# A change to a kernel

A Trainium2 kernel in raw Bass. Each change is traced through the code before it is run; then its result is given, and at the end why.

## The inputs

From the reference program:

~~~python
D_MODEL = 1024
BATCH = 1
SEQ = 512
DEPTH = 1
MLA_HEADS = 8
MLA_NOPE = 64
MLA_ROPE = 32
MLA_V = 64
MLA_QK = MLA_NOPE + MLA_ROPE
MLA_Q_RANK = 384
MLA_KV_RANK = 256
ROPE_THETA = 10000.0
NSA_HEADS = 8
NSA_KV_HEADS = 2
NSA_GROUP = NSA_HEADS // NSA_KV_HEADS
NSA_HEAD_DIM = 64
N_BRANCH = 3
CMP_BLOCK = 32
CMP_STRIDE = 16
CMP_HIDDEN = 128
SEL_BLOCK = 64
SEL_TOP_N = 16
WINDOW = 512
FORCE_SCORE = 1e4
REL_BUCKETS = 32
REL_MAX_DIST = 128
D_FF = 4 * D_MODEL
Q_BLOCK = 128
SEL_Q_BLOCK = 64
EPS = 1e-6
MLA_OUT = MLA_HEADS * MLA_V
NSA_OUT = NSA_HEADS * NSA_HEAD_DIM
MIX_WIDTH = MLA_OUT + NSA_OUT
IN_SPLIT_SIZES = (MLA_Q_RANK, MLA_KV_RANK, MLA_ROPE, NSA_HEADS * NSA_HEAD_DIM,
                  2 * N_BRANCH * NSA_KV_HEADS * NSA_HEAD_DIM, N_BRANCH * NSA_HEADS)
D_IN = sum(IN_SPLIT_SIZES)
kernel_name = "hymba_mla_nsa_hybrid_block"
_drawn_inputs = setup_inputs
def setup_inputs(seed: int = 0) -> dict:
    key = jax.random.key(seed)
    ks = jax.random.split(key, 21)
    L = DEPTH
    def nrm(k, shape, scale):
        return jax.random.normal(k, shape, jnp.float32) * scale
    def gain(k, shape):
        return 1.0 + 0.01 * jax.random.normal(k, shape, jnp.float32)
    return {
        "x": nrm(ks[0], (BATCH, SEQ, D_MODEL), 1.0),
        "ln1_g": gain(ks[1], (L, D_MODEL)),
        "w_in": nrm(ks[2], (L, D_MODEL, D_IN), D_MODEL ** -0.5),
        "mla_cq_norm_g": gain(ks[3], (L, MLA_Q_RANK)),
        "mla_ckv_norm_g": gain(ks[4], (L, MLA_KV_RANK)),
        "mla_w_uq": nrm(ks[5], (L, MLA_Q_RANK, MLA_HEADS * MLA_QK), MLA_Q_RANK ** -0.5),
        "mla_w_ukv": nrm(ks[6], (L, MLA_KV_RANK, MLA_HEADS * (MLA_NOPE + MLA_V)), MLA_KV_RANK ** -0.5),
        "mla_q_gain": gain(ks[7], (L, MLA_QK)),
        "mla_k_gain": gain(ks[8], (L, MLA_QK)),
        "nsa_q_gain": gain(ks[9], (L, NSA_HEAD_DIM)),
        "nsa_k_gain": gain(ks[10], (L, N_BRANCH, NSA_HEAD_DIM)),
        "nsa_cmp_pe": nrm(ks[11], (L, 2, CMP_BLOCK, NSA_HEAD_DIM), 0.1),
        "nsa_cmp_w1": nrm(ks[12], (L, 2, CMP_BLOCK * NSA_HEAD_DIM, CMP_HIDDEN), (CMP_BLOCK * NSA_HEAD_DIM) ** -0.5),
        "nsa_cmp_w2": nrm(ks[13], (L, 2, CMP_HIDDEN, NSA_HEAD_DIM), CMP_HIDDEN ** -0.5),
        "rel_bias": nrm(ks[14], (REL_BUCKETS, NSA_HEADS), 0.5),
        "grp_norm_mla": gain(ks[15], (L, MLA_OUT)),
        "grp_norm_nsa": gain(ks[16], (L, NSA_OUT)),
        "w_o": nrm(ks[17], (L, MIX_WIDTH, D_MODEL), MIX_WIDTH ** -0.5),
        "ln2_g": gain(ks[18], (L, D_MODEL)),
        "w_up": nrm(ks[19], (L, D_MODEL, D_FF), D_MODEL ** -0.5),
        "w_down": nrm(ks[20], (L, D_FF, D_MODEL), D_FF ** -0.5),
    }
def setup_inputs(seed=0):
    import zlib
    import numpy as np
    out = dict(_drawn_inputs(seed))
    spreads = {}
    factors = {'ln1_g': 4.749,
     'mla_cq_norm_g': 8.0,
     'mla_ckv_norm_g': 7.623,
     'mla_q_gain': 8.0,
     'mla_k_gain': 8.0,
     'nsa_q_gain': 8.0,
     'nsa_k_gain': 8.0,
     'grp_norm_mla': 8.0,
     'grp_norm_nsa': 8.0,
     'ln2_g': 7.643}
    for name, (base, spread) in spreads.items():
        noise = np.random.default_rng([zlib.crc32(name.encode()), seed]).standard_normal(out[name].shape)
        drawn = base * np.exp(spread * noise) if base else spread * noise
        out[name] = __import__('jax').numpy.asarray(drawn.astype(out[name].dtype))
    for name, factor in factors.items():
        out[name] = (out[name] * factor).astype(out[name].dtype)
    return out
~~~

## The kernel

This version passes the check below. Parts that the changes do not touch are left out, as marked.

~~~python
from contextlib import ExitStack
import concourse.bass as bass
import numpy as np
from concourse import mybir
F32 = mybir.dt.float32
F32R = mybir.dt.float32r
ALU = mybir.AluOpType
ACT = mybir.ActivationFunctionType
AX = mybir.AxisListType
P = 128
D_MODEL, SEQ, D_FF = 1024, 512, 4096
NT = SEQ // P
KD = D_MODEL // P
HEADS = 8
NOPE, ROPE, QK, VD = 64, 32, 96, 64
Q_RANK, KV_RANK = 384, 256
# ... lines 17 to 25 left out
IN_BLOCKS = {
# ... lines 27 to 30 left out
    "cmp": [(_KV, 256), (_KV + 768, 24)],
# ... lines 32 to 35 left out
def weight_pieces():
    out = []
    def add(what, count, width, split=True, first=0):
        out.extend((what, i, width, split) for i in range(first, count))
    add("cq", 4, 2 * BLOCK_COLS["cq"])
    add("ckv", 4, 2 * BLOCK_COLS["ckv"])
    add("uq", Q_RANK // P, HEADS * QK)
    add("nq", 2, 2 * BLOCK_COLS["nq"])
    add("ukv", KV_RANK // P, HEADS * (NOPE + VD))
    add("nq", 4, 2 * BLOCK_COLS["nq"], first=2)
    add("nkv", 4, 2 * BLOCK_COLS["nkv"])
    add("cmp", 4, 2 * BLOCK_COLS["cmp"])
    add("wo", 3, 1024)
    add("w1", 4, 1024, False)
    add("wo", 8, 1024, first=3)
    for half in range(2):
        add(("up", half), UP_HALF, 1024)
        for c in range(2):
            add(("down", half, c), UP_HALF // 2, 1024)
# ... lines 55 to 64 left out
class Signal:
# ... lines 66 to 68 left out
    def mark(self, key=0):
        self.count += self.step
        self.known[self.name, key] = self.count
        return self.sem, self.step
    def at(self, key=0):
        return self.sem, self.known.get((self.name, key), self.step)
UNITS = [("mla", t, h) for t in range(NT) for h in range(HEADS)]
N_MLA = len(UNITS)
for _b, _t in (("sel", 3), ("win", 3), ("sel", 2), ("win", 2), ("cmp", 3), ("sel", 1), ("cmp", 2), ("win", 1), ("cmp", 1),
               ("sel", 0), ("win", 0), ("cmp", 0)):
    UNITS += [(_b, _t, h) for h in range(1 if _b == "cmp" else HEADS)]
OUTS = list(dict.fromkeys(u[0:2] for u in UNITS))
# ... lines 81 to 83 left out
PARTS = [o for o in OUTS if o[0] in ("win", "cmp")]
# ... lines 85 to 94 left out
ROWS = [(b, t) for b in ("nkv", "cmp") for t in range(NT)]
# ... lines 96 to 105 left out
SQUARE_USERS = sorted([(n + 1, 0, key) for n, key in NORM_AT.items()] + [(n, 1, ("mix", 0, t)) for n, t in OT_HI.items()])
# ... lines 107 to 115 left out
DENSE += [("nkv", t) for t in range(NT)] + [("cmp", t) for t in range(NT)]
# ... lines 117 to 131 left out
SPLIT_AFTER, SPLIT_AT_UNIT = {}, {}
# ... lines 133 to 135 left out
for _m, _n in enumerate(SPLITS[RING:]):
# ... lines 137 to 140 left out
    if _what == "wo":
        SPLIT_AT_UNIT.setdefault(N_MLA + WO_SPLIT[PIECES[_n][1]], []).append(_n)
    elif _g == ("wo", 0, NT - 1, 1):
        SPLIT_AT_UNIT.setdefault(N_MLA + 58, []).append(_n)
    elif _g == ("nkv", NT - 1):
        SPLIT_AT_UNIT.setdefault(1 + unit_of(ROWS.index(_g), PIECES[SPLITS[_m]][1]), []).append(_n)
# ... lines 147 to 151 left out
def out_of(n):
    return OUTS.index(UNITS[n][0:2])
# ... lines 154 to 161 left out
def build(nc, a, out, known):
    with ExitStack() as ctx:
# ... lines 164 to 195 left out
        p_buf = place("p_buf", 2 * 512).rearrange("p (b n) -> p b n", b=2)
# ... lines 197 to 273 left out
        den, rden = stat(8 * 4), stat(8 * 4)
# ... lines 275 to 280 left out
        D, T, S, O = banks[0:2], banks[2:4], banks[4:6], banks[6:8]
# ... lines 282 to 295 left out
        squares, copied, turn_hi = signal("squares"), signal("copied"), signal("turn_hi")
        probs, relu_done, a_hi_done = signal("probs"), signal("relu_done"), signal("a_hi_done")
        ot_copied, ot_rest, normed = signal("ot_copied"), signal("ot_rest"), signal("normed")
        act_pt, exp_small = signal("act_pt"), signal("exp_small")
        summed, scaled, turn_lo = signal("summed"), signal("scaled"), signal("turn_lo")
        lows, dve_pt, o_used = signal("lows"), signal("dve_pt"), signal("o_used")
        mixed_last = signal("mixed_last")
        dve_step, x2_done, sq_done, a_lo_done = signal("dve_step"), signal("x2_done"), signal("sq_done"), signal("a_lo_done")
# ... lines 304 to 307 left out
        def bank_of(kind, key):
            return known.get(("bank", kind, key), 0)
# ... lines 310 to 314 left out
        def used_by(n):
            what, i, _, _ = PIECES[n]
            last = {"uq": Q_RANK // P, "ukv": KV_RANK // P, "wo": 2}.get(what, 4)
# ... lines 318 to 321 left out
            if i % last < last - 1:
# ... lines 323 to 326 left out
        def p_of(n):
            if n < N_MLA and n % 4 >= 2:
                return (p_near, p_mid, p_mid, p_far)[UNITS[n][1]][:, n % 4 - 2, :]
            return p_buf[:, n % 2, :]
        def p_last(n):
            return n - 4 if n < N_MLA + 2 else n - 2
        def pt_of(n):
            if n >= N_MLA:
                return pt_buf[:, n % 2, :]
            return pt_half[:, n % 4, :] if UNITS[n][1] < 2 else pt_far[:, n % 4, :]
# ... lines 337 to 350 left out
        def _(sp):
# ... lines 352 to 354 left out
            for n, (what, i, width, split) in enumerate(PIECES):
# ... lines 356 to 360 left out
                if n == X_AGAIN:
                    sp.wait_ge(*scaled.at(("nq", 0)))
                    sp.wait_ge(*mixed.at(N_MLA - 1))
                    sp.wait_ge(*scores.at(UNITS.index(("win", NT - 1, HEADS - 1))))
# ... lines 365 to 377 left out
        def _(pool):
# ... lines 379 to 382 left out
            def rsqrt(key, out_, in_, width, after=None):
                pool.tensor_scalar(in_, in_, 1.0 / width, EPS, ALU.mult, ALU.add).then_inc(*pool_step.mark(("ms", key)))
# ... lines 385 to 388 left out
            for t in range(NT):
                pool.wait_ge(*squares.at(("ln1", t)))
                rsqrt(("ln1", t), rs_ln[:, t:t + 1], ss_ln[:, t:t + 1], D_MODEL)
            pool.dma_start(onehot, a["onehot"]).then_inc(*onehot_in.mark("table"))
            pool.wait_ge(*consts_in.at())
            pool.tensor_scalar(const("g_q"), const("g_q"), -float(QK) ** -0.5, 1.0, ALU.mult, ALU.mult).then_inc(*pool_step.mark("gq"))
            pool.tensor_scalar(const("g_nq"), const("g_nq"), -float(HD) ** -0.5, 1.0, ALU.mult, ALU.mult).then_inc(*pool_step.mark("gnq"))
            pool.wait_ge(*pool_step.at("gq"))
            for name, tab in (("g_q", tab_q), ("g_k", tab_k)):
                g = const(name)
                for n, lo, hi in ((0, 0, NOPE), (NOPE, NOPE, QK), (QK, NOPE + 16, QK), (QK + 16, NOPE, NOPE + 16)):
                    w = hi - lo
                    gain = g[:, lo:hi].unsqueeze(1).to_broadcast([P, NT, w])
                    if n == 0:
                        ins = pool.tensor_scalar(tab[:, :, 0:w], gain, 1.0, 1.0, ALU.mult, ALU.mult)
                    else:
                        ins = pool.tensor_tensor(tab[:, :, n:n + w], gain, rope[:, :, n - NOPE:n - NOPE + w], ALU.mult)
                ins.then_inc(*pool_step.mark(name))
            for c, (b, width) in enumerate((("cq", Q_RANK), ("ckv", KV_RANK))):
                for t in range(NT):
                    pool.wait_ge(*squares.at((b, t)))
                    rsqrt((b, t), rs_c[:, c * NT + t:c * NT + t + 1], ss_c[:, c * NT + t:c * NT + t + 1], width)
            for t in range(NT):
                ins = pool.tensor_scalar(ss_kr[:, t:t + 1], ss_kr[:, t:t + 1], QK * EPS, 1.0, ALU.add, ALU.mult)
            ins.then_inc(*pool_step.mark("kr"))
            def head_rsqrt(name, t):
                b = t % 2
                ss, rs = ss_row[:, 8 * b:8 * b + 8], rs_row[:, 8 * b:8 * b + 8]
                pool.wait_ge(*summed.at((name, t)))
                pool.tensor_tensor(rs, ss, half_neg, ALU.pow).then_inc(*rsqrt_done.mark((name, t)))
            def rotate(name, t):
                tab = tab_q if name == "uq" else tab_k
                row = qk_row[:, t % 2, :].rearrange("p (h n) -> p h n", h=HEADS)
                fin = qk_out.rearrange("p (h n) -> p h n", h=HEADS)
                tmp = rope_t.rearrange("p (h n) -> p h n", h=HEADS)
                i = QK_ROWS.index((name, t))
                if i:
                    pool.wait_ge(*roped.at(QK_ROWS[i - 1]))
                pool.wait_ge(*scaled.at((name, t)))
                for lo, src in ((0, NOPE + 16), (16, NOPE)):
                    sin = tab[:, t, QK + lo:QK + lo + 16].unsqueeze(1).to_broadcast([P, HEADS, 16])
                    ins = pool.tensor_tensor(tmp[:, :, lo:lo + 16], row[:, :, src:src + 16], sin, ALU.mult)
                ins.then_inc(*pool_step.mark(("rot", name, t)))
                pool.wait_ge(*pool_step.at(("rot", name, t)))
                pool.wait_ge(*dve_step.at(("gain", name, t)))
                pool.tensor_tensor(fin[:, :, NOPE:QK], fin[:, :, NOPE:QK], tmp, ALU.add).then_inc(*roped.mark((name, t)))
            pool.wait_ge(*dve_step.at("vec3"))
            pool.dma_start(vec_dram, bias_vec).then_inc(*vec_out.mark())
            head_rsqrt(*QK_ROWS[0])
            for i, key in enumerate(QK_ROWS[:-2]):
                head_rsqrt(*QK_ROWS[i + 1])
                rotate(*key)
            head_rsqrt(*QK_ROWS[-1])
            pool.wait_ge(*vec_out.at())
            pool.wait_ge(*dense_done.at(("ukv", NT - 1, 1)))
            pool.dma_start(bias, bass.AP(vec_dram.tensor, 0, [[1, P], [VEC, HEADS], [1, SEQ]])).then_inc(*bias_in.mark())
            def norm_rsqrt(key):
                j = NORMS.index(key) % 2
                n = 8 if key[0] == "nq" else 4
                pool.wait_ge(*summed.at(key))
                rsqrt(key, rs_row[:, 8 * j:8 * j + n], ss_row[:, 8 * j:8 * j + n], HD)
            def weigh(n):
                kind, t, h = UNITS[n]
                p = p_of(n)[:, 0:(t + 1) * P]
                d = h + 8 * (out_of(n) % 4)
                pool.wait_ge(*dve_step.at(("rden", n)))
                pool.tensor_scalar(p, p, rden[:, d:d + 1], 1.0, ALU.mult, ALU.mult).then_inc(*normed.mark(n))
# ... lines 456 to 466 stand in the diff
                    ot_rsqrt(OT_RS[n])
            pool.wait_ge(*scores.at(N_MLA - 1))
            pool.memset(v_diag, 0.0)
            pool.memset(hid_v, 0.0)
            pool.memset(hid_k, 0.0)
            pool.memset(k_cmp, 0.0).then_inc(*pool_step.mark("zeros"))
            for h in range(HEADS):
                pool.dma_start(bias_ct[32 * (h % 4):32 * (h % 4) + 32, h // 4, :],
                               bass.AP(vec_dram.tensor, h * VEC + NEAR, [[CMP_STRIDE, NC], [1, SEQ]])
                               ).then_inc(*biasc_in.mark(h))
            def mix_row_of(g, t):
                pool.wait_ge(*squares.at(("mix", g, t)))
                at = g * NT + t
                rsqrt(("mix", g, t), rs_mix[:, at:at + 1], ss_mix[:, at:at + 1], 512)
                i = MIXES.index((g, t))
                if (g, t) == (1, 0):
                    return
                if i >= 2:
                    pool.wait_ge(*turned.at(("mix", *MIXES[i - 2])))
                pool.wait_ge(*rsqrt_done.at(("mix", g, t)))
                if i == 0:
                    pool.wait_ge(*dense_done.at(("wo", 0, 0, 1)))
                pool.tensor_scalar(mix_row[:, i % 2, :], o_nsa[:, t % 2, :], rs_mix[:, at:at + 1], 1.0, ALU.mult, ALU.mult).then_inc(*mix_done.mark((g, t)))
            def sum_branches(kind, t):
                if kind == "cmp":
                    pool.wait_ge(*o_summed.at(("win", t)))
                pool.wait_ge(*dve_step.at(("o", kind, t)))
                pool.tensor_tensor(o_nsa[:, t % 2, :], o_nsa[:, t % 2, :], raw_row[:, PARTS.index((kind, t)) % 2, :], ALU.add).then_inc(*o_summed.mark((kind, t)))
            pool.wait_ge(*pair_lo.at(("k", NT - 1)))
            pool.dma_start(gain_ln2, a["gain_ln2"]).then_inc(*gain2_in.mark())
            for n, t in OT_RS.items():
                if n > N_MLA:
                    ot_rsqrt(t)
            pool.wait_ge(*dve_step.at("kc_ss"))
            rsqrt("kc", kc_rs[0:64, :], kc_ss[0:64, :], HD)
            for t in (3, 2):
                sum_branches("win", t)
            for t in (3, 2):
                sum_branches("cmp", t)
                mix_row_of(1, t)
            for kind in ("win", "cmp"):
                sum_branches(kind, 1)
            def ln2_rsqrt(t):
                pool.wait_ge(*squares.at(("ln2", t)))
                rsqrt(("ln2", t), rs_ln[:, t:t + 1], ss_ln[:, t:t + 1], D_MODEL)
            mix_row_of(1, 1)
            ln2_rsqrt(3)
            ln2_rsqrt(2)
            mix_row_of(1, 0)
            ln2_rsqrt(1)
            ln2_rsqrt(0)
        @block.scalar
        def _(act):
            act.dma_start(ident, a["consts"][:, 0:P]).then_inc(*ident_in.mark())
            def split_hi(n):
                m, width = SPLIT_AT[n], PIECES[n][2]
                act.wait_ge(*raw_in[n % RAW].at(n))
                if m >= RING:
                    act.wait_ge(*used_by(SPLITS[m - RING]))
                if PIECES[n][0] == "wo":
                    act.wait_ge(*consts_in.at())
                    for j, gain in enumerate(group_gains(n)):
                        ins = act.activation(w_hi[:, m % RING, 512 * j:512 * j + 512], raw[:, n % RAW, 512 * j:512 * j + 512], ACT.Copy, scale=gain)
# ... lines 530 to 532 left out
            def after(group):
                for n in SPLIT_AFTER.get(group, ()):
                    split_hi(n)
            def to_hi(key, dst, cols, width):
                act.wait_ge(*turned.at(key))
                src = TD[bank_of("T", key)][:, 0:cols * width].rearrange("p (k s) -> p k s", k=cols)
                if key[0] == "mix":
                    src = backwards(src)
                act.activation(dst, src, ACT.Copy).then_inc(*turn_hi.mark(key))
            def ln1_square(t):
                act.wait_ge(*x_in[t].at())
                if t:
                    act.wait_ge(*squares.at(("ln1", t - 1)))
                act.activation(ln_sq, x[:, t, :], ACT.Square, accum_out=ss_ln[:, t:t + 1]).then_inc(*squares.mark(("ln1", t)))
# ... lines 547 to 557 left out
            def cq_out(t):
                key = ("cq", t)
                act.wait_ge(*dense_done.at(key))
                if t:
                    act.wait_ge(*squares.at(("cq", t - 1)))
                act.activation(square[:, 0:Q_RANK], latent_bank(t)[:, 0:Q_RANK], ACT.Square, accum_out=ss_c[:, t:t + 1]).then_inc(*squares.mark(key))
                act.activation(c_row[:, t, 0:Q_RANK], latent_bank(t)[:, 0:Q_RANK], ACT.Copy).then_inc(*copied.mark(key))
            def ckv_out(t):
# ... lines 566 to 568 left out
                act.wait_ge(*squares.at(("ckv", t - 1) if t else ("cq", NT - 1)))
                act.activation(square[:, KV_RANK:KV_RANK + ROPE], bank[:, KV_RANK:KV_RANK + ROPE], ACT.Square, accum_out=ss_kr[:, t:t + 1]).then_inc(*squares.mark(("kr", t)))
                act.activation(square[:, 0:KV_RANK], bank[:, 0:KV_RANK], ACT.Square, accum_out=ss_c[:, NT + t:NT + t + 1]).then_inc(*squares.mark(key))
# ... lines 572 to 605 left out
            for i, (name, t) in enumerate(QK_ROWS):
# ... lines 607 to 615 left out
                for c in range(2):
# ... lines 617 to 619 left out
                    act.activation(sq[:, 4 * c:4 * c + 4, :], src[c][:, :, 0:n], ACT.Square).then_inc(*squares.mark((name, t, c)))
# ... lines 621 to 627 left out
                for m in ROW_SPLITS.get(i, ()):
# ... lines 629 to 637 left out
            def exp_unit(n):
                kind, t, h = UNITS[n]
                nk = 2 * P if kind == "cmp" else (t + 1) * P
# ... lines 641 to 647 left out
                if kind == "cmp":
                    act.activation(p_of(n)[:, 0:nk], s_buf[:, n % 2, 0:nk], ACT.Exp, scale=-1.0).then_inc(*probs.mark(n))
                else:
                    m, d = (h + 8 * out_of(n)) % 16, h + 8 * (out_of(n) % 4)
                    act.activation(p_of(n)[:, 0:nk], s_buf[:, n % 2, 0:nk], ACT.Exp, scale=-1.0,
                                   bias=neg_max[:, m:m + 1], accum_out=den[:, d:d + 1]).then_inc(*probs.mark(n))
            def pt_out(n):
                kind, t, h = UNITS[n]
                nk = 2 * P if kind == "cmp" else (t + 1) * P
# ... lines 657 to 660 left out
            def compress_in(t):
                act.wait_ge(*dense_done.at(("cmp", t)))
                bank = D[bank_of("D", ("cmp", t))]
                act.wait_ge(*scaled.at(("nkv", NT - 2 + t // 2)))
                act.activation(raw_cmp[:, t, :], bank[:, 0:256], ACT.Copy).then_inc(*copied.mark(("raw", t)))
                act.activation(gates[:, t, :], bank[:, 256:280], ACT.Exp, scale=-1.0).then_inc(*copied.mark(("cmp", t)))
            def norm_in(key):
# ... lines 668 to 671 left out
                if b == "nq":
                    act.activation(square.rearrange("p (r n) -> p r n", r=4), n_q[:, :, t * P:(t + 1) * P], ACT.Square).then_inc(*squares.mark(key))
# ... lines 674 to 679 left out
                act.activation(two_b(square), src[:, :, 0, :], ACT.Square).then_inc(*squares.mark(key))
                act.activation(n_v[:, t, :, :], src[:, :, 1, :], ACT.Copy).then_inc(*copied.mark(("nv", t)))
                act.activation(two_b(raw_row[:, t % 2, :]), src[:, :, 0, :], ACT.Copy).then_inc(*copied.mark(key))
            def ot_out(t):
# ... lines 684 to 687 left out
                if square_before(("mix", 0, t)):
                    act.wait_ge(*summed.at(square_before(("mix", 0, t))))
                act.activation(square, O[t % 2], ACT.Square).then_inc(*squares.mark(("mix", 0, t)))
            def pair_his(n):
                if n in PAIR_KEYS:
                    t = PAIR_KEYS[n]
                    cols = slice(t * P, (t + 1) * P)
                    act.wait_ge(*dense_done.at(("cmp", t)))
# ... lines 696 to 700 left out
                if n in PAIR_QUERIES:
                    t = PAIR_QUERIES[n]
                    dst = q_pairs[t]
                    if n >= N_MLA:
                        act.wait_ge(*(scores.at(UNITS.index(("win", 2, HEADS - 1))) if t == 0 else mixed.at(N_MLA - 1)))
# ... lines 706 to 711 left out
            def mla_step(n):
# ... lines 713 to 719 left out
                for m in UNIT_SPLITS.get(n, ()):
# ... lines 721 to 727 left out
            def mix_square(g, t):
                i = MIXES.index((g, t))
                if i:
                    act.wait_ge(*squares.at(("mix", *MIXES[i - 1])))
                else:
                    act.wait_ge(*summed.at(SQUARE_USERS[-1]))
                act.activation(square, o_nsa[:, t % 2, :], ACT.Square, accum_out=ss_mix[:, g * NT + t:g * NT + t + 1]).then_inc(*squares.mark(("mix", g, t)))
            def ln_square(t):
                act.wait_ge(*x2_done.at((1, t, 1)))
                if t < NT - 1:
                    act.wait_ge(*squares.at(("ln2", t + 1)))
                act.activation(ln2_sq, x[:, t, :], ACT.Square, accum_out=ss_ln[:, t:t + 1]).then_inc(*squares.mark(("ln2", t)))
# ... lines 740 to 742 left out
            last = len(UNITS)
            for n in range(last + 6):
                if n - 4 >= 0 and n - 4 < N_MLA and (n - 4) % 2 == 0:
                    pt_out(n - 4)
                if n - 3 >= N_MLA and n - 3 < last and (n - 3) % 2 == 0:
                    pt_out(n - 3)
                if n - 1 >= 0 and n - 1 < last:
# ... lines 750 to 763 left out
                if done >= N_MLA and (done < last) and UNITS[done][0] == "cmp" and UNITS[done][1] > 0:
                    t = UNITS[done][1]
                    act.wait_ge(*o_summed.at(("cmp", t)))
                    mix_square(1, t)
                done = n - 10
                if done >= N_MLA and UNITS[done][0] == "cmp" and UNITS[done][1]:
                    t = UNITS[done][1]
                    to_hi(("mix", 1, t), act_hi[:, 4:8, t * P:(t + 1) * P], 4, P)
                for m in SPLIT_AT_UNIT.get(n, ()):
# ... lines 773 to 778 left out
            act.wait_ge(*o_used.at(("cmp", 0)))
            mix_square(1, 0)
            ln_square(1)
            to_hi(("mix", 1, 0), act_hi[:, 4:8, 0:P], 4, P)
# ... lines 783 to 801 left out
        def _(dve):
# ... lines 803 to 814 left out
            def after(group):
                for n in SPLIT_AFTER.get(group, ()):
                    split_lo(n)
            def to_lo(key, dst, hi, cols):
                dve.wait_ge(*turn_hi.at(key))
                src = TD[bank_of("T", key)][:, 0:cols * P].rearrange("p (k s) -> p k s", k=cols)
                if key[0] == "mix":
# ... lines 822 to 884 left out
            def head_sums(name, t):
                n = QK if name == "uq" else NOPE
                dve.wait_ge(*squares.at((name, t, 1)))
                ss = ss_row[:, 8 * (t % 2):8 * (t % 2) + 8]
                dve.tensor_reduce(ss, qk_sq[:, 0:HEADS * n].rearrange("p (h n) -> p h n", h=HEADS),
                                  AX.X, ALU.add).then_inc(*dve_step.mark(("ss", name, t)))
# ... lines 891 to 893 left out
                if name == "uq":
                    dve.tensor_scalar(ss, ss, 1.0 / QK, EPS, ALU.mult, ALU.add).then_inc(*summed.mark((name, t)))
                else:
                    dve.tensor_scalar(ss, ss, ss_kr[:, t:t + 1], 1.0 / QK, ALU.add, ALU.mult).then_inc(*summed.mark((name, t)))
# ... lines 898 to 919 left out
            for i, key in enumerate(QK_ROWS):
# ... lines 921 to 925 left out
                for m in ROW_SPLITS.get(i + 1, ())[0:2]:
# ... lines 927 to 929 left out
                for m in ROW_SPLITS.get(i + 1, ())[2:]:
                    split_lo(SPLITS[m])
            def low_unit(n):
                kind, t, h = UNITS[n]
# ... lines 934 to 936 left out
                if n >= 2:
                    dve.wait_ge(*probs.at(n - 2))
                if kind == "cmp":
                    s = s_buf[:, b, 0:256]
                    s3 = s.rearrange("p (h c) -> p h c", h=HEADS)
                    nm = neg_max[:, (8 * out_of(n)) % 16:(8 * out_of(n)) % 16 + 8]
                    dve.tensor_tensor(s.rearrange("p (g n) -> p g n", g=2), bank[:, 0:256].rearrange("p (g n) -> p g n", g=2),
                                      bias_c[:, t, :, :], ALU.add).then_inc(*dve_step.mark(("c0", t)))
                    dve.wait_ge(*dve_step.at(("c0", t)))
                    dve.tensor_reduce(nm, s3, AX.X, ALU.min).then_inc(*dve_step.mark(("c1", t)))
# ... lines 947 to 951 left out
                m = (h + 8 * out_of(n)) % 16
                other = const("mask")[:, SEQ - nk:] if kind == "mla" else bias[:, h, SEQ - nk:]
                dve.tensor_tensor_reduce(s_buf[:, b, 0:nk], bank[:, 0:nk], other, 1.0, LEAST, ALU.add, ALU.min,
                                         neg_max[:, m:m + 1]).then_inc(*lows.mark(n))
            def pt_out(n):
                kind, t, h = UNITS[n]
                nk = 2 * P if kind == "cmp" else (t + 1) * P
# ... lines 959 to 962 left out
            def out_row(kind, t):
                m = OUTS.index((kind, t))
                bank = O[m % 2].rearrange("p (h n) -> p h n", h=HEADS)
                d, r = den[:, 8 * (m % 4):8 * (m % 4) + 8], rden[:, 8 * (m % 4):8 * (m % 4) + 8]
                n = max(i for i, u in enumerate(UNITS) if u[0] == kind and u[1] == t)
                dve.wait_ge(*probs.at(n))
                if kind == "cmp":
                    dve.wait_ge(*dve_step.at(("den", t)))
# ... lines 971 to 974 left out
                j = ("cmp", "sel", "win").index(kind)
# ... lines 976 to 983 left out
                else:
# ... lines 985 to 991 left out
                    if t == 0:
                        dve.wait_ge(*dve_step.at(("o", kind, t)))
                        dve.wait_ge(*o_used.at(("sel" if kind == "win" else "win", t)))
                        dve.tensor_tensor(o_nsa[:, t % 2, :], o_nsa[:, t % 2, :], tmp, ALU.add).then_inc(*o_used.mark((kind, t)))
            def nsa_sum(key):
                j = NORMS.index(key) % 2
                n = 8 if key[0] == "nq" else 4
                dve.wait_ge(*squares.at(key))
                dve.tensor_reduce(ss_row[:, 8 * j:8 * j + n], square[:, 0:n * HD].rearrange("p (h n) -> p h n", h=n),
                                  AX.X, ALU.add).then_inc(*summed.mark(key))
# ... lines 1002 to 1018 left out
                    dve.wait_ge(*turned.at(NORMS[i - 2]))
                else:
                    dve.wait_ge(*roped.at(QK_ROWS[-1]))
                if b == "nq" and t == NT - 1:
                    dve.wait_ge(*turned.at((*QK_ROWS[-1], 1)))
                fin = o_nsa[:, j, :]
                if b == "nq":
                    gain = const("g_nq").unsqueeze(1).unsqueeze(1).to_broadcast([P, 2, 4, HD])
                    dve.tensor_tensor(fin.rearrange("p (r g n) -> p g r n", r=4, g=2), row.rearrange("p (g r) n -> p g r n", g=2),
                                      gain, ALU.mult).then_inc(*scaled.mark(key))
                else:
                    gain = const("g_nk")[:, HD:3 * HD].rearrange("p (b n) -> p b n", b=2).unsqueeze(2).to_broadcast([P, 2, 2, HD])
                    dve.tensor_tensor(fin[:, 0:256].rearrange("p (b g n) -> p b g n", b=2, g=2), row.rearrange("p (b g) n -> p b g n", b=2),
                                      gain, ALU.mult).then_inc(*scaled.mark(key))
            def nsa_turned(key):
                b, t = key
                k = 4 if b == "nq" else 2
                dve.wait_ge(*turned.at(key))
                dst = (n_q if b == "nq" else n_k)[:, :, t * P:(t + 1) * P]
                src = TD[bank_of("T", key)][:, 0:k * P].rearrange("p (k s) -> p k s", k=k)
                dve.tensor_copy(dst, backwards(src) if b == "nq" else src).then_inc(*dve_step.mark(("turned", key)))
            def gate_row(t):
                dve.wait_ge(*copied.at(("cmp", t)))
                g = gates[:, t, :]
                dve.tensor_scalar(g, g, 1.0, None, ALU.add).then_inc(*dve_step.mark(("g0", t)))
                dve.wait_ge(*dve_step.at(("g0", t)))
                dve.reciprocal(g, g).then_inc(*dve_step.mark(("g1", t)))
            def pair_los(n):
                if n - 1 in PAIR_KEYS:
                    t = PAIR_KEYS[n - 1]
                    cols = slice(t * P, (t + 1) * P)
                    dve.wait_ge(*pair_hi.at(("k", t)))
                    for g in range(2):
                        ps = slice(64 * g, 64 * g + 64)
                        for half in range(2):
                            ins = dve.tensor_tensor(act_lo[64 * half:64 * half + 64, 4 + g:8:2, cols], n_k[ps, :, cols],
                                                    act_hi[ps, 4 + g:8:2, cols].bitcast(F32), ALU.subtract)
                    ins.then_inc(*pair_lo.mark(("k", t)))
                if n - 1 in PAIR_QUERIES:
                    t = PAIR_QUERIES[n - 1]
                    dst = q_pairs[t]
                    cols = slice(t * P, (t + 1) * P)
                    dve.wait_ge(*pair_hi.at(("q", t)))
                    dve.tensor_tensor(dst[64:128, 0:4, :], n_q[0:64, :, cols], dst[0:64, 0:4, :].bitcast(F32), ALU.subtract)
                    dve.tensor_tensor(dst[64:128, 4:8, :], n_q[64:128, :, cols], dst[64:128, 4:8, :].bitcast(F32),
                                      ALU.subtract).then_inc(*pair_lo.mark(("q", t)))
            dve.wait_ge(*pool_step.at("gnq"))
            def mla_step(n):
                if n in HEADS_AT:
                    head_rows(*HEADS_AT[n])
                if n - 5 in NORM_AT:
                    nsa_turned(NORM_AT[n - 5])
                if n - 3 in NORM_AT:
                    nsa_row(NORM_AT[n - 3])
                if n - 1 in NORM_AT:
                    nsa_sum(NORM_AT[n - 1])
                if n - 1 in ROW_END[NT:]:
                    gate_row(ROW_END.index(n - 1) - NT)
                for m in UNIT_SPLITS.get(n, ()):
                    split_lo(SPLITS[m])
            def unit_den(n):
                d = UNITS[n][2] + 8 * (out_of(n) % 4)
                dve.wait_ge(*probs.at(n))
                dve.reciprocal(rden[:, d:d + 1], den[:, d:d + 1]).then_inc(*dve_step.mark(("rden", n)))
# ... lines 1083 to 1090 stand in the diff
                dve.tensor_reduce(ot_sum, by_token, AX.X, ALU.add).then_inc(*summed.mark(("mix", 0, t)))
            def ot_mean(t):
                dve.wait_ge(*turned.at(("ss", t)))
                dve.tensor_scalar(ss_mix[:, t:t + 1], O[t % 2][:, 0:1], 1.0 / 512, EPS, ALU.mult, ALU.add).then_inc(*dve_step.mark(("ms", t)))
            def low_taps(t):
                bank = TD[bank_of("T", ("taps", t))][:, 0:2 * P].rearrange("p (j s) -> p j s", j=2)
                lo = int(t == 0)
                for i in range(2):
                    dve.wait_ge(*copied.at(("taps", t, i)))
                    dve.tensor_copy(tap_planes[HD:P, 2 * i:2 * i + 2, t * P - 1 + lo:(t + 1) * P - 1],
                                    bank[HD * i:HD * i + HD, :, lo:]).then_inc(*dve_step.mark(("taps", t, i)))
            def mix_lows(g, t):
                at = (slice(None), slice(4 * g, 4 * g + 4), slice(t * P, (t + 1) * P))
                to_lo(("mix", g, t), act_lo[at], act_hi[at], 4)
            def compress(u):
                if u == KC_AT:
                    dve.wait_ge(*turned.at("kc"))
                    dve.tensor_copy(kc_row, S[1][0:64, TAIL:TAIL + HD]).then_inc(*dve_step.mark("kc0"))
                    dve.wait_ge(*dve_step.at("kc0"))
                    dve.tensor_tensor(kc_sq, kc_row, kc_row, ALU.mult).then_inc(*dve_step.mark("kc1"))
                    dve.wait_ge(*dve_step.at("kc1"))
                    dve.tensor_reduce(kc_ss[0:64, :], kc_sq, AX.X, ALU.add).then_inc(*dve_step.mark("kc_ss"))
                if u == VC_AT:
                    dve.wait_ge(*turned.at("vc"))
                    for h in range(4):
                        ps = slice(32 * h, 32 * h + 32)
                        dve.tensor_copy(v_diag[ps, :, HD * h:HD * h + HD],
                                        S[1][0:NC, TAIL:TAIL + 2 * HD].rearrange("p (g n) -> p g n", g=2)).then_inc(*dve_step.mark(("vd", h)))
                if u == KT_AT - 1:
                    dve.wait_ge(*rsqrt_done.at("kc"))
                    dve.scalar_tensor_tensor(kc_sq, kc_row, kc_rs[0:64, :], const("g_nk", 64)[:, 0:HD], ALU.mult, ALU.mult).then_inc(*dve_step.mark("kc2"))
                if u == KT_AT:
                    dve.wait_ge(*turned.at("kcT"))
                    dve.tensor_copy(k_cmp[0:64, 0:NC], S[1][0:64, TAIL:TAIL + NC]).then_inc(*dve_step.mark("k0"))
                    dve.tensor_copy(k_cmp[64:128, NC:2 * NC], S[1][0:64, TAIL + NC:TAIL + 2 * NC]).then_inc(*dve_step.mark("k_cmp"))
                if u in (1, 3, 5, 7):
                    low_taps(u // 2)
                if u == 4:
                    dve.wait_ge(*turned.at("gt"))
                    dve.tensor_copy(gate_t.rearrange("p (t s) -> p t s", t=NT),
                                    backwards(TD[bank_of("T", "gt")][0:24, :].rearrange("p (t s) -> p t s", t=NT))).then_inc(*dve_step.mark("gt"))
                if u == 6:
                    dve.wait_ge(*turned.at("gates"))
                    dve.tensor_copy(gates, TD[bank_of("T", "gates")][:, 0:NT * 24].rearrange("p (t n) -> p t n", t=NT)).then_inc(*dve_step.mark("gates"))
                if u in (8, 9):
                    g = u - 8
                    dve.wait_ge(*turned.at(("bc", g)))
                    dve.tensor_copy(bias_c[:, :, g, :], TD[bank_of("T", ("bc", g))].rearrange("p (t n) -> p t n", t=NT)).then_inc(*dve_step.mark(("bc", g)))
                if u == 9:
                    dve.wait_ge(*turned.at(("bc", 1)))
                    dve.tensor_copy(tap_planes[:, 4:6, 0:CMP_BLOCK:2], const("pe").rearrange("p (kv l) -> p kv l", kv=2)).then_inc(*dve_step.mark("pe_rows"))
                if u in (14, 18):
                    kv = (u - 14) // 4
                    dve.wait_ge(*turned.at(("hid", kv)))
                    bank = TD[bank_of("T", ("hid", kv))]
                    dve.tensor_copy(pe_col[:, kv:kv + 1], bank[:, 2 * N_CMP:2 * N_CMP + 1]).then_inc(*dve_step.mark(("pe", kv)))
                    dve.wait_ge(*dve_step.at(("pe", kv)))
                    dve.tensor_scalar(z_buf[:, 0, kv, :], bank[:, 0:2 * N_CMP], pe_col[:, kv:kv + 1], None, ALU.add).then_inc(*dve_step.mark(("z", kv)))
                if u in (16, 21):
                    kv = (u - 16) // 5
                    dve.wait_ge(*exp_small.at(kv))
                    e = z_buf[:, 1, kv, :]
                    dve.tensor_scalar(e, e, 1.0, None, ALU.add).then_inc(*dve_step.mark(("e1", kv)))
                    dve.wait_ge(*dve_step.at(("e1", kv)))
                    dve.reciprocal(z_buf[:, 2, kv, :], e).then_inc(*dve_step.mark(("e2", kv)))
                    dve.wait_ge(*dve_step.at(("e2", kv)))
                    z = z_buf[:, 0, kv, :].rearrange("p (g c) -> p g c", g=2)
                    r = z_buf[:, 2, kv, :].rearrange("p (g c) -> p g c", g=2)
                    if kv == 0:
                        dve.wait_ge(*pool_step.at("zeros"))
                        dve.tensor_tensor(hid_k.rearrange("p (g c) -> p g c", g=2)[:, :, 0:N_CMP], z, r, ALU.mult).then_inc(*dve_step.mark("hid_k"))
                    else:
                        dve.tensor_tensor(hid_v[:, :, 0:N_CMP], z, r, ALU.mult).then_inc(*dve_step.mark("hid_v"))
            def residual(g, t, c):
                dve.wait_ge(*dense_done.at(("wo", g, t, c)))
                xs = x[:, t, 512 * c:512 * c + 512]
                if g == 0:
                    dve.wait_ge(*x_back.at(NT - 1))
                    dve.wait_ge(*rsqrt_done.at(("mix", 0, t)))
                    dve.scalar_tensor_tensor(xs, D[bank_of("D", ("wo", g, t, c))], rs_mix[:, t:t + 1], xs,
                                             ALU.mult, ALU.add).then_inc(*x2_done.mark((g, t, c)))
                    return
                dve.wait_ge(*x2_done.at((0, t, c)))
                dve.tensor_tensor(xs, D[bank_of("D", ("wo", g, t, c))], xs, ALU.add).then_inc(*x2_done.mark((g, t, c)))
            last = len(UNITS)
            for n in range(last + 9):
                if n - 4 >= 0 and n - 4 < N_MLA and (n - 4) % 2 == 1:
                    pt_out(n - 4)
                if n - 3 >= N_MLA and n - 3 < last and (n - 3) % 2 == 1:
# ... lines 1180 to 1208 stand in the diff
                        residual(g, t, c)
                done = n - 11
                if done >= N_MLA and done < last and UNITS[done][0] == "cmp":
                    mix_lows(1, UNITS[done][1])
                for t in (3, 2):
                    if n - N_MLA == LN2_AT[t][1]:
                        dve.wait_ge(*gain2_in.at())
                        ln2_rows(t)
                    if n - N_MLA == LN2_AT[t][2]:
                        ln_lows(t, "ln2")
            dve.wait_ge(*rsqrt_done.at(("mix", 1, 0)))
            dve.wait_ge(*turned.at(("mix", 1, 2)))
            dve.tensor_scalar(mix_row[:, 1, :], o_nsa[:, 0, :], rs_mix[:, NT:NT + 1], None, ALU.mult).then_inc(*mixed_last.mark())
            ln2_rows(1)
            mix_lows(1, 0)
            ln_lows(1, "ln2")
            residual(1, 0, 0)
            after(("wo", 1, 0, 0))
            residual(1, 0, 1)
            ln2_rows(0)
            after(("wo", 1, 0, 1))
            ln_lows(0, "ln2")
            for half in range(2):
                for f in range(UP_HALF):
                    dve.wait_ge(*relu_done.at((half, f)))
                    if f >= 2 or half:
                        dve.wait_ge(*a_lo_done.at((half, f - 2) if f >= 2 else (0, UP_HALF - 2 + f)))
                    dve.tensor_tensor(sq_b[:, f % 2, :], relu_b[:, f % 2, :], relu_b[:, f % 2, :], ALU.mult).then_inc(*sq_done.mark((half, f)))
                    after(("up", half, f))
                    dve.wait_ge(*a_hi_done.at((half, f)))
                    dve.tensor_tensor(a_lo[:, f, :], sq_b[:, f % 2, :], a_hi[:, f, :].bitcast(F32), ALU.subtract).then_inc(*a_lo_done.mark((half, f)))
                for c in range(2):
                    for i in range(UP_HALF // 2):
                        after(("down", half, c, i))
                    for t in range(NT):
                        dve.wait_ge(*mixed.at(("down", half, c, t)))
                        xs = x[:, t, 512 * c:512 * c + 512]
                        if half:
                            dve.wait_ge(*x2_done.at(("part", c, t)))
                        done = y_done.mark((t, c)) if half else x2_done.mark(("part", c, t))
                        dve.tensor_tensor(xs, down_banks(half, c)[t], xs, ALU.add).then_inc(*done)
        @block.tensor
        def _(pe):
            bank_users = {"D": [], "T": []}
            def take(kind, key, freed_by):
                users = bank_users[kind]
                if len(users) >= 2:
                    sig, k = users[-2]
                    pe.wait_ge(*sig.at(k))
                known["bank", kind, key] = len(users) % 2
                users.append((sig_key := freed_by))
                return (D if kind == "D" else T)[(len(users) - 1) % 2]
            def three(dst, act_cols, n, w_cols, start, stop):
                a_h, a_l = act_cols
                w_h, w_l = w_cols
                pe.matmul(dst, a_h, w_h, start=start, stop=False)
                pe.matmul(dst, a_h, w_l, start=False, stop=False)
                return pe.matmul(dst, a_l, w_h, start=False, stop=stop)
            def piece(what, i):
                n = PIECE_AT[what, i]
                pe.wait_ge(*lo_done.at(n))
                m = SPLIT_AT[n] % RING
                return w_hi[:, m, :], w_lo[:, m, :]
            def used(ins, what, i):
# ... lines 1273 to 1414 left out
            def score_unit(n):
                kind, t, h = UNITS[n]
                nk = (t + 1) * P
                bank = S[n % 2]
                if n >= 2:
                    pe.wait_ge(*(dve_step.at(("c0", UNITS[n - 2][1])) if UNITS[n - 2][0] == "cmp" else lows.at(n - 2)))
# ... lines 1421 to 1429 left out
                elif kind == "cmp":
# ... lines 1431 to 1441 left out
            def turn_unit(n):
                kind, t, h = UNITS[n]
                pe.wait_ge(*(normed if kind == "mla" else probs).at(n))
                count = 2 if kind == "cmp" else t + 1
                turn(("p", n), [p_of(n)[:, j * P:(j + 1) * P] for j in range(count)], (act_pt if n % 2 == 0 else dve_pt, n))
            def mix_unit(n):
                kind, t, h = UNITS[n]
                m = out_of(n)
                bank = O[m % 2]
                pe.wait_ge(*(act_pt if n % 2 == 0 else dve_pt).at(n))
                if h == 0 or kind == "cmp":
                    k2, t2 = OUTS[m - 2]
                    pe.wait_ge(*(dve_step.at(("ms", t2)) if k2 == "mla" else o_used.at((k2, t2)) if k2 == "sel" else dve_step.at(("o", k2, t2))))
                if kind == "cmp":
# ... lines 1456 to 1462 left out
            def mix_pair(n):
                _, t, h = UNITS[n]
# ... lines 1465 to 1473 left out
            def ot_squares(t):
                pe.wait_ge(*summed.at(("mix", 0, t)))
# ... lines 1476 to 1498 left out
            def turn_mix(g, t):
                pe.wait_ge(*(mixed_last.at() if (g, t) == (1, 0) else mix_done.at((g, t))))
                turn(("mix", g, t), [mix_row[:, MIXES.index((g, t)) % 2, k * P:(k + 1) * P] for k in range(4)],
                     (turn_lo, ("mix", g, t)), kind="D")
            def compress(u):
                if u == 0:
                    pe.wait_ge(*copied.at(("cmp", NT - 1)))
# ... lines 1506 to 1521 left out
            def project_out(g, t, c, j):
                key = ("wo", g, t, c)
                if j == 0:
                    take("D", key, (x2_done, (g, t, c)))
                    pe.wait_ge(*(turn_lo.at(("mix", g, t)) if g else ot_rest.at(t)))
# ... lines 1527 to 1548 left out
            last = len(UNITS)
            for n in range(last + 10):
                if n == N_MLA:
                    pe.wait_ge(*dve_step.at(("turned", NORMS[-1])))
                if n < last:
                    if UNITS[n] == ("cmp", NT - 1, 0):
# ... lines 1555 to 1566 left out
                if n - 4 >= N_MLA and n - 4 < last:
# ... lines 1568 to 1570 left out
                if n - 2 >= N_MLA and n - 2 < last:
# ... lines 1572 to 1576 left out
                if n - 9 >= N_MLA and n - 9 < last and UNITS[n - 9][0] == "cmp":
                    turn_mix(1, UNITS[n - 9][1])
                for job in WO_AT.get(n - N_MLA, ()):
# ... lines 1580 to 1583 left out
                if n == last + 6:
# ... lines 1585 to 1692 left out
~~~

## The check

Each version is built for the chip and then run in the instruction-level simulator with its race detector on. The run must end, and the outputs must be finite and agree with the reference within bounds. A version can fail by a data race, a semaphore race, a deadlock, NaN or inf, wrong values, a read of memory that it has not written, or a refusal by the build. The simulator fills memory that was never written with NaN and refuses most reads of bytes that still belong to an earlier tile.

## Change 1, to the kernel above

~~~diff
--- before.py
+++ after.py
@@ -456,11 +456,11 @@
             def ot_rsqrt(t):
                 pool.wait_ge(*dve_step.at(("ms", t)))
                 pool.tensor_tensor(rs_mix[:, t:t + 1], ss_mix[:, t:t + 1], half_neg[:, 0:1], ALU.pow).then_inc(*rsqrt_done.mark(("mix", 0, t)))
-            for n in range(N_MLA + 1):
+            for n in range(N_MLA + 2):
                 if n - 1 in HEADS_AT:
                     rotate(*HEADS_AT[n - 1])
-                if n >= 1:
-                    weigh(n - 1)
+                if n >= 2:
+                    weigh(n - 2)
                 if n - 2 in NORM_AT:
                     norm_rsqrt(NORM_AT[n - 2])
                 if n in OT_RS:
@@ -1083,8 +1083,8 @@
             def ot_low(t):
                 bank = O[t % 2].rearrange("p (c s) -> p c s", c=4)
                 dve.wait_ge(*ot_copied.at(t))
+                dve.wait_ge(*squares.at(("mix", 0, t)))
                 dve.tensor_tensor(ot_lo[t], backwards(bank), ot_hi[t].bitcast(F32), ALU.subtract).then_inc(*ot_rest.mark(t))
-                dve.wait_ge(*squares.at(("mix", 0, t)))
                 if t:
                     dve.wait_ge(*turned.at(("ss", t - 1)))
                 by_token = square.rearrange("p (c s) -> p s c", c=4)[:, ::-1, :]
@@ -1180,29 +1180,29 @@
                     pt_out(n - 3)
                 if n == N_MLA:
                     dve.wait_ge(*bias_in.at())
+                if n - 2 >= N_MLA and n - 2 < last and UNITS[n - 2][0] == "cmp":
+                    t, m = UNITS[n - 2][1], out_of(n - 2)
+                    dve.wait_ge(*probs.at(n - 2))
+                    dve.tensor_reduce(den[:, 8 * (m % 4):8 * (m % 4) + 8], p_buf[:, (n - 2) % 2, 0:256].rearrange("p (h c) -> p h c", h=HEADS),
+                                      AX.X, ALU.add).then_inc(*dve_step.mark(("den", t)))
                 if n < last:
                     low_unit(n)
                 compress(n - N_MLA)
                 pair_los(n)
                 if n < N_MLA:
                     mla_step(n)
-                if n >= 1 and n - 1 < N_MLA:
-                    unit_den(n - 1)
+                if n >= 2 and n - 2 < N_MLA:
+                    unit_den(n - 2)
                 if n in OT_LO:
                     ot_low(OT_LO[n])
                 if n in OT_MS:
                     ot_mean(OT_MS[n])
-                if n - 1 >= N_MLA and n - 1 < last and UNITS[n - 1][0] == "cmp":
-                    t, m = UNITS[n - 1][1], out_of(n - 1)
-                    dve.wait_ge(*probs.at(n - 1))
-                    dve.tensor_reduce(den[:, 8 * (m % 4):8 * (m % 4) + 8], p_buf[:, (n - 1) % 2, 0:256].rearrange("p (h c) -> p h c", h=HEADS),
-                                      AX.X, ALU.add).then_inc(*dve_step.mark(("den", t)))
                 done = n - 5
                 if done >= N_MLA and done < last:
                     kind, t, h = UNITS[done]
                     if kind == "cmp" or h == HEADS - 1:
                         out_row(kind, t)
-                for m in SPLIT_AT_UNIT.get(n, ()):
+                for m in SPLIT_AT_UNIT.get(n - 1, ()):
                     split_lo(m)
                 for g, t, c, j in WO_AT.get(n - N_MLA, ()):
                     if j:
~~~

### Trace

1. Diff, in order.
 - Pool loop: `range(N_MLA + 1)` becomes `range(N_MLA + 2)`, and `weigh(n - 1)` becomes `weigh(n - 2)`. Touches `rden`, the MLA p buffers, `normed`, and the other tests in that loop.
 - `ot_low`: the wait on `squares ("mix", 0, t)` moves above the subtraction that reads `O[t % 2]` and marks `ot_rest`.
 - DVE loop: the cmp `den` reduction of unit u moves from late in trip u+1 to before `low_unit` in trip u+2. It reads `p_buf[:, u % 2, 0:256]`.
 - `unit_den(n - 1)` becomes `unit_den(n - 2)`.
 - `SPLIT_AT_UNIT.get(n)` becomes `.get(n - 1)` on DVE only.

2. Trip counts. N_MLA = 4·8 = 32. The NSA list holds 4 sel and 4 win outputs of 8 units and 4 cmp units: 64 + 4 = 68, so `last` = 100. Old Pool trips 0..32 gave weigh 0..31; new trips 0..33 give weigh(0) at 2, weigh(15) at 17 and weigh(31) at 33. DVE runs n = 0..108. `unit_den` now gives unit 0 at 2, unit 15 at 17 and unit 31 at 33. Every `rden` mark has one reader in the same numbered trip, so no unit is lost or repeated.

3. Does the added Pool trip 33 run anything else? `HEADS_AT[32]` and `NORM_AT[31]` are now tested. DVE calls `head_rows` from `mla_step(n)`, which runs only for n < 32. The definitions of both tables are left out. `OT_RS` needs more care: the later loop takes every key above 32, so a key 33 would now run `ot_rsqrt` twice. The input `ss_mix[:, t]` is not changed by it, so the second result equals the first, and `mark` records the later count for readers. That duplicate leaves right values and a wait that will be met; whether its second write of `rs_mix` is ordered after the first is left open here.

4. Can the later `rden` starve the PE? `turn_unit(u)` waits `normed.at(u)` for MLA. ACT and DVE take `pt_out(u)` at trip u+4, after which `mix_pair` can go. For u = 15: scores(15), probs from ACT trip 16, `rden` in DVE trip 17, weigh in Pool trip 17, p turn, copy out in trip 19. DVE trip 17 first needs scores(17), issued in PE trip 17. The PE lines that place the MLA turn are left out; the copy's place at u+4 leaves room for it after score(u+2). Nothing printed makes a cycle.

5. The p buffers. `p_last(n)` is n-4 up to unit 33, so the buffer of unit u is wanted by exp(u+4), in ACT trip u+5. Normalization in trip u+2 and the turn precede that. Delaying by one trip does not require exp to overwrite a live p. `rden` and `den` use h + 8·(out % 4), so a column returns only four outputs later.

6. Which orders vanish because DVE waits for probs(n-2), not probs(n-1)? `low_unit(n)` has its own `dve.wait_ge(*probs.at(n - 2))` before writing `s_buf[:, n % 2]`. `neg_max` has 16 columns: the tightest mixed sequence is sel1, cmp2, win1. Win1 head 0 reuses sel1 head 0's column, nine units earlier, already covered by probs(n-2). A cmp unit writes eight columns belonging two outputs back, whose last unit is at least n-2. This closes.

7. The end of MLA. Could DVE trip 33 block before `unit_den(31)`? It runs `pt_out(29)`, `low_unit(33)`, `compress(1)` with `low_taps(0)`, and `pair_los(33)`. The dangerous form is a `PAIR_QUERIES[32]`: ACT would wait `mixed.at(31)`, needing `unit_den(31)` behind `pair_los(33)`. But `mixed(31)` also needs DVE `pt_out(31)` at trip 35, so such a key would have hung the version that passes already. Keys that wait for mixed(31) lie later. `low_taps(0)` needs its PE turn and ACT copy; their placing is left out, and nothing printed ties them to weigh(31).

8. The cmp reduction. For ("cmp", 3), the four previous outputs hold 32 units, so u = 64; the reduction moves from trip 65 to the start of trip 66. Is `p_buf[:, 0]` overwritten first? exp(66) waits for the lows/bias of unit 66, produced by `low_unit(66)`, which DVE issues after the reduction; the Trainium skill page on VectorE's queue (TensorE page, queue depths) says that engine is strict FIFO. The old position was also between low(65) and low(66), so the overwrite gate is the same. RAW on p is covered by `probs.at(n - 2)`. `out_row` comes at trip 69 and waits `("den", t)`. The last cmp is u = 99: trip 101, then out_row at 104, inside 0..108.

9. `ot_low`. New sequence: ot_copied, squares, subtract, ot_rest, then the reduction over `square`. Does the ACT Square wait for the subtraction? The visible gate is `summed.at(square_before(...))`, an earlier sum; lines 684-687 are left out. On the printed lines ACT copies, then squares, with no wait for `ot_rest`. The PSUM page says ScalarE and VectorE reading one bank and quadrant together collide; the new wait separates the Square from the subtraction. The later `by_token` reduction still has the squares wait ahead of it, and the PE waits for `ot_rest` only get later. No cycle on the visible lines.

10. Low splits. ACT does split_hi for key k in trip k, DVE now in trip k+1. Key 90 (N_MLA + 58) goes to trip 91; the loop reaches 108, so no plausible key drops off. Who waits? `piece` in PE waits `lo_done.at(n)`. A cycle through `piece` needs a piece used in PE trip k itself, since DVE trip k+1 needs score(k+1). For nkv keys, `1 + unit_of(...)` places the refill behind the old slot's use, while the new piece is one RING later. Key 90 likewise refills after ("wo", 0, 3, 1). For `WO_SPLIT`, the values are left out; a split at exactly its use trip would hang, but no line shows that. ACT and DVE agree on pieces; hi_done is only earlier relative to the low split. `known` keys counts by piece, so a changed order still names the right increment.

11. Weighing. The dependencies move together: unit_den and weigh by one trip, the den reduction barely at all, the squares wait toward more order. The riskiest new access is DVE's read of `p_buf[:, (n - 2) % 2]`, closed by `probs.at(n - 2)` before it and by its position ahead of `low_unit(n)`. The remaining exposure is a hang through the delayed low split or the omitted ACT lines in `ot_out`; neither follows from the printed code. The forecast is a pass, with deadlock the main alternative.

Verdict before the run: it passes the check (chance of passing: 75 in 100).

### Result

The version passed the check.

## Why change 1 passed

A near version failed with a data race:

~~~text
PsumBankConflict: PSUM bank conflict (core 0): DVE READ(bank6) and the earlier Activation READ(bank6) both use PSUM bank 6, partitions 0-31, and nothing orders them: the earlier instruction is Activation instruction #157 and engine DVE is only synchronized with Activation instructions through #156.
Prior Instruction I-1020 : ACT Activation wait:S[summed]>=12 out=[dt.float32@square_72_set:[[512, 128], [1, 512]]] in=[dt.float32@bank6_set:[[512, 128], [1, 512]], 0, 1, 0] func=ActivationFunctionType.Square  update:S[squares]++1
[cut]
~~~

From that version to this one:

~~~diff
--- before.py
+++ after.py
@@ -1084,6 +1084,6 @@
                 bank = O[t % 2].rearrange("p (c s) -> p c s", c=4)
                 dve.wait_ge(*ot_copied.at(t))
+                dve.wait_ge(*squares.at(("mix", 0, t)))
                 dve.tensor_tensor(ot_lo[t], backwards(bank), ot_hi[t].bitcast(F32), ALU.subtract).then_inc(*ot_rest.mark(t))
-                dve.wait_ge(*squares.at(("mix", 0, t)))
                 if t:
                     dve.wait_ge(*turned.at(("ss", t - 1)))
~~~

Most exposed was the pair of reads of `O[t % 2]`: ACT's `act.activation(square, O[t % 2], ACT.Square)` and DVE's subtraction in `ot_low`. `dve.wait_ge(*ot_copied.at(t))` orders DVE only after a copy, and the Square is a separate instruction. The rule comes from the PSUM skill page and the message: two engines must not access one bank and quadrant unordered, reads included.

The near version differs only in where `dve.wait_ge(*squares.at(("mix", 0, t)))` stands. There it followed the subtraction. The message names a DVE READ of bank6 against Activation #157, whose printed form is the Square from bank6 to `square`, updating `squares`; DVE was synchronized only through #156, likely the copy. `O` is `banks[6:8]`, so bank6 is `O[0]`. Moved above the subtraction, the wait covers #157.

The original kernel had the late wait too and passed. What likely protected it was `unit_den(n - 1)`, which ran just before `ot_low` and waited `probs.at(n - 1)`, a later ACT result than the Square. This change made that `unit_den(n - 2)`, so the cover went. The placing of `ot_out` and the values of `OT_LO` are left out, so this part is likely, not shown.

On a chip. No chip run of this version is shown, and a pass in the simulator leaves that open.

The trace in hindsight. The forecast was right. Step 9 decided it: the new wait "separates the Square from the subtraction", with the read-against-read rule. It did not see that delaying `unit_den` made that wait necessary, and step 11 named `p_buf` as riskiest instead of the O bank.

Step 6 is false at "whose last unit is at least n-2": for all four cmp units the last unit of the output two back is n-9, so the `neg_max` argument stands. Its closing "This closes" is too wide: the order between the Square and the subtraction is not in its list. Step 9 says that ACT copies "on the printed lines", but only the Square of `ot_out` is printed; the copy is in left-out lines.

Steps 3, 4, 7, 9 and 10 rest partly on left-out tables or lines. The pass settles the doubts about a hang from the later low split and the omitted `ot_out` lines, in the simulator.

To carry over. When a change makes one engine wait for an older result of another, check each nearby PSUM access that the newer wait may have ordered by accident, two reads of one bank included, and find the wait that names that access itself.
